# A change to a kernel

A Trainium2 kernel in raw Bass. Each change is traced through the code before it is run; then its result is given, and at the end why.

## The inputs

From the reference program:

~~~python
D_MODEL = 1024
BATCH = 1
SEQ = 512
DEPTH = 2
GRID_W = 64
Q_BLOCK = 128
N_BRANCHES = 4
BRANCH_WIDTH = 256
A_Q_HEADS = 4
A_KV_HEADS = 2
A_HEAD_DIM = 64
ROPE_THETA = 10000.0
SSM_HEADS = 4
SSM_HEAD_DIM = 64
SSM_GROUPS = 2
SSM_STATE = 128
SSM_CONV = 5
SSM_CHUNK = 128
DIFF_HEADS = 4
DIFF_QK_DIM = 32
DIFF_V_DIM = 64
REL_BUCKETS = 32
REL_MAX_DIST = 128
SGU_GROUPS = 4
SGU_GROUP_DIM = 64
SGU_CHUNK = 128
N_EXPERTS = 16
EC_CAPACITY = 2
D_FF_EXPERT = 1024
PLE_DIM = 256
EPS = 1e-6
IN_SIZES = (
    A_Q_HEADS * A_HEAD_DIM, A_KV_HEADS * A_HEAD_DIM, A_KV_HEADS * A_HEAD_DIM,
    SSM_HEADS * SSM_HEAD_DIM, SSM_HEADS * SSM_HEAD_DIM,
    SSM_GROUPS * SSM_STATE, SSM_GROUPS * SSM_STATE, SSM_HEADS, SSM_HEADS,
    DIFF_HEADS * 2 * DIFF_QK_DIM, DIFF_HEADS * 2 * DIFF_QK_DIM, DIFF_HEADS * DIFF_V_DIM,
    2 * SGU_GROUPS * SGU_GROUP_DIM,
)
IN_WIDTH = sum(IN_SIZES)
CONV_CH = SSM_HEADS * SSM_HEAD_DIM + 2 * SSM_GROUPS * SSM_STATE
N_MIXERS = 2
def setup_inputs(seed=0):
    out = dict(first_inputs(seed))
    for name, value in second_inputs(seed + 1).items():
        if name != "x":
            out[name + "_2"] = value
    return out
def setup_inputs(seed=0):
    import zlib
    import numpy as np
    out = dict(_drawn_inputs(seed))
    spreads = {}
    factors = {'g_qnorm': 6.839, 'g_knorm': 6.635, 'd_skip': 2.954, 'g_ple': 3.607, 'ffn_conv_b_2': 2.77}
    for name, (base, spread) in spreads.items():
        noise = np.random.default_rng([zlib.crc32(name.encode()), seed]).standard_normal(out[name].shape)
        drawn = base * np.exp(spread * noise) if base else spread * noise
        out[name] = __import__('jax').numpy.asarray(drawn.astype(out[name].dtype))
    for name, factor in factors.items():
        out[name] = (out[name] * factor).astype(out[name].dtype)
    return out
~~~

## The kernel

This version passes the check below. Parts that the changes do not touch are left out, as marked.

~~~python
import math
from contextlib import ExitStack, contextmanager
import concourse.bass as bass
import numpy as np
from concourse import mybir
F32 = mybir.dt.float32
F32R = mybir.dt.float32r
ALU = mybir.AluOpType
ACT = mybir.ActivationFunctionType
AXX = mybir.AxisListType.X
P = 128
S = 512
D = 1024
TB = S // P
KT = D // P
# ... lines 16 to 36 left out
class Signal:
# ... lines 38 to 41 left out
    def inc(self):
        self.made += 1
        return self.sem, 1
    def dma(self):
        self.made += 16
        return self.sem, 16
    def ge(self, n):
        return self.sem, self.base + n
# ... lines 50 to 57 left out
class Signals:
# ... lines 59 to 68 left out
    def part(self):
        kept = set(self.all)
# ... lines 71 to 87 left out
class Ring:
    def __init__(self, v, ctx, size, raw_slots, at=None):
        nc, sig = v.nc, v.sig
# ... lines 91 to 98 left out
        self.loaded = [sig(f"w_loaded{i}") for i in range(raw_slots)]
        self.hi_made, self.lo_made = sig("w_hi_made"), sig("w_lo_made")
        self.hi_start, self.lo_start = self.hi_made.made, self.lo_made.made
        self.tiles, self.due, self.elems, self.summed = 0, {}, {}, {}
# ... lines 103 to 105 left out
    def lo_ready(self, n):
        return self.lo_made.sem, self.lo_start + n + 1
# ... lines 108 to 113 left out
        for at, src in srcs:
# ... lines 115 to 134 left out
class Dense:
    def __init__(self, v, ctx, tiles, raw_slots=3, banks=None, at=None, ring=None, first_banks=()):
        self.v, self.tiles = v, tiles
        sig = v.sig
        self.ring = ring or Ring(v, ctx, max(t.elems for t in tiles), raw_slots, at)
# ... lines 140 to 146 left out
        summed = sig("group_summed")
        for n in range(len(tiles)):
            self.ring.summed[self.n0 + n] = summed.sem, summed.base + self.first[n + 1]
        banks = banks or v.ps
        self.bank, self.before, last_in = [], [], {}
# ... lines 152 to 176 left out
    def run(self, pool=None, after_load=None, side=None, lead=None, tail=None, following=()):
        v, tiles, first, flat, ring, n0 = self.v, self.tiles, self.first, self.flat, self.ring, self.n0
        act_n, dve_n, count = self.act_n, self.dve_n, len(self.tiles)
        nc, sig = v.nc, v.sig
        summed, act_took, dve_took = sig("group_summed"), sig("act_took"), sig("dve_took")
# ... lines 182 to 212 left out
        def _(act):
# ... lines 214 to 217 left out
            for n, t in enumerate(tiles):
# ... lines 219 to 226 left out
                for i, g in enumerate(t.groups):
                    if side:
                        side.act_mid(act, first[n] + i)
                    if g.act:
                        act.wait_ge(*summed.ge(first[n] + i + 1))
# ... lines 232 to 239 left out
        def _(dve):
# ... lines 241 to 244 left out
            for n, t in enumerate(tiles):
# ... lines 246 to 254 left out
                for i, g in enumerate(t.groups):
# ... lines 256 to 258 left out
                    if g.dve:
                        k = first[n] + i
                        dve.wait_ge(*summed.ge(k + 1))
# ... lines 262 to 282 left out
        def raw_stage(pe):
# ... lines 284 to 293 left out
            pe.wait_ge(*ring.lo_ready(n0))
# ... lines 295 to 313 left out
            pe.wait_ge(*ring.lo_ready(n0 + 1))
# ... lines 315 to 318 left out
            for n in range(2, count):
                pe.wait_ge(*ring.lo_ready(n0 + n))
# ... lines 321 to 358 left out
        def first_tile_by_rows(pe, n):
# ... lines 360 to 369 left out
            if raw:
                pe.wait_ge(*summed.ge(first[n]))
# ... lines 372 to 378 left out
            for i, ins in enumerate(last):
                ins.then_inc(*summed.inc())
        @block.tensor
        def _(pe):
# ... lines 383 to 386 left out
            for n, t in enumerate(() if whole else tiles):
                if lead and n == lead.tile:
                    lead.pe_before_tile(pe)
                pe.wait_ge(*ring.lo_ready(n0 + n))
# ... lines 391 to 403 left out
                for i, g in enumerate(t.groups):
# ... lines 405 to 417 left out
                    last.then_inc(*summed.inc())
# ... lines 419 to 424 left out
        for k, bank in enumerate(self.bank):
            v.bank_taken[id(bank)] = [act_took.ge(act_n[k]), dve_took.ge(dve_n[k])]
        sig.stage_end()
class Norm:
    tile, raw, behind, whole_stage = 0, False, 0, False
    def __init__(self, v, turn, gains, sq, dense=None, groups=None):
        def sig(name):
            return v.sig(f"{name}{turn}")
        self.v, self.gains, self.sq, self.bank = v, gains, sq, v.ps[7]
        self.squares, self.gathered, self.summed, self.rms, self.rstd, self.rows, self.scaled, self.hi_done, self.lo_done = (
            sig(n) for n in Norm.SIGNALS)
# ... lines 436 to 446 left out
    def gathered_to(self, n):
        return self.gathered.sem, self.gathered_before + n
# ... lines 449 to 451 left out
    def gather_squares(self, eng):
        for kt in range(1, 6):
# ... lines 454 to 456 left out
            eng.tensor_tensor(self.sq[:, 0, :], self.sq[:, 0, :], self.sq[:, kt, :], ALU.add).then_inc(*self.gathered.inc())
    def sums(self, pe):
        pe.wait_ge(*self.gathered_to(5))
        for n, kt in enumerate((0, 6, 7)):
# ... lines 461 to 464 left out
        last.then_inc(*self.summed.inc())
    def root_table(self, act):
        act.activation(self.v.unused[:], self.v.ones[:, 0:TB], ACT.Sqrt)
    def root(self, act):
        act.wait_ge(*self.summed.ge(1))
        act.activation(self.v.rms[:], self.bank[:, 0:TB], ACT.Sqrt, scale=1.0 / D, bias=self.v.eps[:, 0:1]).then_inc(*self.rms.inc())
# ... lines 471 to 474 left out
        for tb in range(TB):
# ... lines 476 to 480 left out
    def scale(self, dve):
        v = self.v
        dve.wait_ge(*self.rows.ge(1))
        for kt in range(KT):
# ... lines 485 to 488 left out
        for kt in range(KT):
# ... lines 490 to 492 left out
        kt = self.kt_of.get(k)
# ... lines 494 to 517 left out
        for kt in range(KT):
# ... lines 519 to 523 left out
class RawNorm(Norm):
    raw = True
    def __init__(self, v, turn, gains, sq, dense, groups, at, rows_at, low_at=None):
# ... lines 527 to 534 left out
        self.ring, self.next, self.raw_groups = dense.ring, dense.n0 + 1, [dense.bank[k][:, 0:g.n] for k, g in enumerate(dense.tiles[0].groups)]
# ... lines 536 to 539 left out
    def raw_high(self, act, kt):
        act.wait_ge(*self.added(kt))
        act.activation(self.raw_hi[:, kt, :], self.v.x[:, kt, :], ACT.Copy, scale=self.gains[:, kt:kt + 1]).then_inc(*self.raw_high_done.inc())
# ... lines 543 to 547 left out
        kt = self.kt_of.get(k)
# ... lines 549 to 552 left out
        kt = self.kt_of.get(k)
        if kt is not None and 1 <= kt <= self.rests_in_tail:
            self.raw_rest(dve, kt - 1)
    def gather_from(self, eng, first, end):
        for kt in range(first, end):
# ... lines 558 to 560 left out
            eng.tensor_tensor(self.sq[:, 0, :], self.sq[:, 0, :], self.sq[:, kt, :], ALU.add).then_inc(*self.gathered.inc())
# ... lines 562 to 565 left out
    def sums(self, pe):
        pe.wait_ge(*self.gathered_to(KT - 1))
        for tb in range(TB):
            last = pe.matmul(self.bank[:, tb:tb + 1], self.sq[:, 0, tb * P:(tb + 1) * P], self.v.ones[:, 0:1], start=(tb == 0), stop=(tb == TB - 1))
        last.then_inc(*self.summed.inc())
    def act_start(self, act):
        for kt in range(self.in_tail, KT):
            self.square(act, kt)
        for kt in range(self.in_tail, KT):
# ... lines 575 to 578 left out
        for kt in range(self.rests_in_tail, KT):
# ... lines 580 to 595 left out
        for kt in range(KT):
# ... lines 597 to 612 left out
        kt = self.kt_of.get(k)
# ... lines 614 to 618 left out
class RouterNorm(Norm):
# ... lines 620 to 638 left out
        for tb in range(TB):
# ... lines 640 to 645 left out
        for kt in range(first, end):
# ... lines 647 to 652 left out
        for tb in range(TB):
# ... lines 654 to 661 left out
        kt = self.kt_of.get(k)
# ... lines 663 to 671 left out
    def gather_squares(self, eng):
        total = self.square_of(0)[:]
        for kt in range(1, 7):
# ... lines 675 to 677 left out
            eng.tensor_tensor(total, total, self.square_of(kt)[:], ALU.add).then_inc(*self.gathered.inc())
    def sums(self, pe):
        for n, kt in enumerate((0, 7)):
# ... lines 681 to 683 left out
        last.then_inc(*self.summed.inc())
class StartNorm(Norm):
    def added(self, kt):
        return self.loaded[kt // 2]
    def gather_squares(self, dve):
        for kt in range(1, KT):
# ... lines 690 to 692 left out
            dve.tensor_tensor(self.sq[:, 0, :], self.sq[:, 0, :], self.sq[:, kt, :], ALU.add).then_inc(*self.gathered.inc())
    def sums(self, pe):
        pe.wait_ge(*self.gathered_to(KT - 1))
        for tb in range(TB):
            last = pe.matmul(self.bank[:, tb:tb + 1], self.sq[:, 0, tb * P:(tb + 1) * P], self.v.ones[:, 0:1], start=(tb == 0), stop=(tb == TB - 1))
        last.then_inc(*self.summed.inc())
# ... lines 699 to 710 left out
class DoubleNorm(Norm):
# ... lines 712 to 716 left out
        for tb in range(TB):
# ... lines 718 to 721 left out
        kt = self.kt_of.get(k)
# ... lines 723 to 731 left out
    def roots(self, act):
        v = self.v
        act.wait_ge(*self.summed.ge(1))
        act.activation(v.rms[:], self.sum_of(0), ACT.Sqrt, scale=1.0 / D, bias=v.eps[:, 0:1]).then_inc(*self.rms.inc())
        act.wait_ge(*self.second_sum.ge(1))
        act.activation(v.rms2[:], v.rstd2[:], ACT.Sqrt, scale=1.0 / D, bias=v.eps[:, 0:1]).then_inc(*self.rms.inc())
# ... lines 738 to 747 left out
    def pe_before_tile(self, pe):
        self.part(pe, KT - 1).then_inc(*self.summed.inc())
# ... lines 750 to 755 left out
        for kt in kts:
            dve.scalar_tensor_tensor(out=v.x[:, kt, :], in0=v.x[:, kt, :], scalar=v.gains[:, 48 + kt:49 + kt], in1=v.ps[6][:],
                                     op0=ALU.mult, op1=ALU.mult).then_inc(*self.x_gained.inc())
class RawDoubleNorm(RawNorm, DoubleNorm):
    behind, in_tail, rests_in_tail, sums_row, spread_row = 1, 7, 6, 3, 7
    def tail_pe(self, pe, k):
        kt = self.kt_of.get(k)
# ... lines 763 to 778 left out
    def sums(self, pe):
        self.part(pe, KT - 2)
        self.part(pe, KT - 1).then_inc(*self.summed.inc())
# ... lines 782 to 785 left out
def last_norm(v, norm):
    nc, sig = v.nc, v.sig
    ready, stored = sig("out_ready"), sig("out_stored")
    block = v.block
    @block.sync
    def _(sp):
        for kt in range(KT):
            sp.wait_ge(*ready.ge(kt + 1))
            sp.dma_start(v.out[kt * P:(kt + 1) * P, :], v.x[:, kt, :]).then_inc(*stored.dma())
        sp.wait_ge(*stored.ge(16 * KT))
# ... lines 796 to 802 left out
        for kt in range(KT):
# ... lines 804 to 809 left out
def h_slices(v, kt, c0=0, n=S):
# ... lines 811 to 815 left out
def tokens_out(v, tb, cols, n, act=None, dve=None):
# ... lines 817 to 832 left out
class SmallValues:
# ... lines 834 to 836 left out
    def load(self, sp):
        v = self.v
        sp.dma_start(v.cols[:], v.io["cols"][self.layer, :, :].rearrange("a p c -> p (a c)")).then_inc(*self.cols_loaded.dma())
        sp.dma_start(v.w_router[:, :, 0:16], v.io["w_router"][self.layer, :, :].rearrange("a (k p) e -> p (a k) e", p=P)).then_inc(*self.cols_loaded.dma())
# ... lines 841 to 862 left out
        at = COLS["conv_w"][0]
# ... lines 864 to 870 left out
def start_stage(v, norm, x_loaded):
    nc, sig = v.nc, v.sig
# ... lines 873 to 875 left out
        return nc.alloc_sbuf_tensor_at(name, shape, F32, offset=v.layer_base + at)
    v.rel_wide, onehot, table = place("rel_wide", [P, W], 84 * K), place("bucket_onehot", [32, W], 64 * K), place("rel_table", [32, P], 68 * K)
    tables, loaded, early, made = sig("rel_tables_loaded"), sig("constants_loaded"), sig("norm_constants_loaded"), sig("rel_made")
# ... lines 879 to 881 left out
    def _(sp):
        for i in range(4):
            sp.dma_start(v.x[:, 2 * i:2 * i + 2, :], v.io["x_t"].rearrange("(k p) t -> p k t", p=P)[:, 2 * i:2 * i + 2, :]).then_inc(*x_loaded[i].dma())
        first, second = mixer_first(v)
        v.ring.load(sp, 0, first)
        for dst, src in v.const_loads[2:]:
            sp.dma_start(dst, src).then_inc(*loaded.dma())
        v.ring.load(sp, 1, second)
        sp.wait_ge(*loaded.ge(16 * len(v.const_loads[2:])))
    @block.tensor
    def _(pe):
        pe.wait_ge(*tables.ge(32))
        for i in range(2):
            pe.matmul(v.ps[3 + i][:], table[:], onehot[:, i * S:(i + 1) * S], start=True, stop=True).then_inc(*made.inc())
# ... lines 896 to 898 left out
    def _(act):
        for dst, src in ((table[:], v.io["rel_rep"]), (onehot[:], v.io["c_onehot"])):
            act.dma_start(dst, src).then_inc(*tables.dma())
        for dst, src in v.const_loads[0:2] + [(v.gains[:], v.io["gains"])]:
            act.dma_start(dst, src).then_inc(*early.dma())
        for kt in range(KT):
# ... lines 905 to 921 left out
class MixerWork:
# ... lines 923 to 928 left out
        nc, sig = v.nc, v.sig
        K = 1024
        def place(name, shape, at, dt=F32):
            return nc.alloc_sbuf_tensor_at(v.name(name), shape, dt, offset=v.layer_base + at)
        self.v, self.sig = v, sig
# ... lines 934 to 965 left out
        at = e_at + 8 * K
# ... lines 967 to 1018 left out
        for j, at in enumerate(self.SSM):
# ... lines 1020 to 1022 left out
        for j, at in enumerate(self.SSM):
# ... lines 1024 to 1039 left out
        for k, at in enumerate(self.CONV_GATE):
# ... lines 1041 to 1083 left out
        for j, at in enumerate(self.SSM):
# ... lines 1085 to 1100 left out
        for u, (at, norm, _, _, _) in enumerate(self.DIFF):
            if at == slot:
                self.diff_maxima(dve, u)
        for u, (at, norm, _, _, _) in enumerate(self.DIFF):
            if norm == slot:
                self.diff_normalise(dve, u)
        for u, (at, norm, _, _, out) in enumerate(self.GQA):
# ... lines 1108 to 1132 left out
        for j, at in enumerate(self.SSM):
            if slot == at + 6:
                self.ssm_off(dve, j)
        for j, at in enumerate(self.SSM):
# ... lines 1137 to 1141 left out
        for j, at in enumerate(self.SSM):
# ... lines 1143 to 1149 left out
        sig = self.sig
# ... lines 1151 to 1158 left out
    def roots(self, act, name, n, width, tiles, banks):
        summed, logs, rstd = (self.sig(name + s) for s in ("_summed", "_logs", "_rstd"))
        for i in range(n):
            act.wait_ge(*summed.ge(i + 1))
            act.activation(tiles[i][:], banks[i][:], ACT.Ln, scale=1.0 / width, bias=self.v.eps[:, 0:1]).then_inc(*logs.inc())
        for i in range(n):
            act.wait_ge(*logs.ge(i + 1))
            act.activation(tiles[i][:], tiles[i][:], ACT.Exp, scale=-0.5).then_inc(*rstd.inc())
# ... lines 1167 to 1231 left out
    def diff_exps(self, act, u):
        for r in range(4):
            p = self.probs[u % 3][r][:]
            act.wait_ge(*self.sig("diff_maxed").ge(4 * u + r + 1))
            act.activation(p, p, ACT.Exp, bias=self.nmax[u % 3][:, r:r + 1], scale=-1.0, accum_out=self.total[u % 3][:, r:r + 1]).then_inc(*self.sig("diff_exped").inc())
# ... lines 1237 to 1414 left out
    def dt_exp(self, act):
        act.wait_ge(*self.sig("dt_dve").ge(1))
        act.activation(self.e1[:], self.r1[:], ACT.Exp, scale=-1.0).then_inc(*self.sig("dt_act").inc())
# ... lines 1418 to 1491 left out
        at = 4 * d + 2 * g
# ... lines 1493 to 1526 left out
    def ssm_start_exp(self, act, j):
# ... lines 1528 to 1530 left out
        for i in range(2):
            half = slice(64 * i, 64 * i + 64)
# ... lines 1533 to 1628 left out
def mixer(v, lead, turn):
    nc, sig, layer = v.nc, v.sig, v.layer
# ... lines 1631 to 1693 left out
    loads = ExpertLoads(v)
    def side_loads(sp, n):
        if n == 2 and v.layer.start == 0:
            v.small_values.load(sp)
            sp.wait_ge(*sig("rel_copied").ge(2))
            for h in range(4):
                dst = v.rel_scratch[h:h + 1, :].rearrange("a (p r w) -> (a p) r w", r=4, w=REL_W)
                sp.dma_start(dst, v.rel_wide[32 * h:32 * h + 32, :].unsqueeze(1).to_broadcast([32, 4, REL_W])).then_inc(*v.rel_stored.dma())
        if n == 2:
            sp.dma_start(m.ws[:], v.io["w_spatial_t"][layer, :, :, :].rearrange("a p g t -> p (a g) t")).then_inc(*sig("sgu_tables").dma())
            sp.dma_start(m.bs[:], v.io["b_spatial_r"][layer, :, :, :].rearrange("a p g t -> p (a g) t")).then_inc(*sig("sgu_tables").dma())
        if n == 3:
            sp.wait_ge(v.rel_stored.sem, 64)
            for h in range(4):
                src = v.rel_scratch[h:h + 1, 127:127 + P * (REL_W - 1)].rearrange("a (p w) -> p (a w)", w=REL_W - 1)[:, 0:896]
                sp.dma_start(m.rel[:, h, :], src).then_inc(*sig("rel_loaded").dma())
            sp.dma_start(m.cos[:], v.io["c_cos"]).then_inc(*sig("rope_tables").dma())
            sp.dma_start(m.sin[:], v.io["c_sin"]).then_inc(*sig("rope_tables").dma())
            sp.dma_start(m.strict[:], v.io["c_strict"]).then_inc(*sig("ssm_tables").dma())
        first = n - (len(tiles) - 3)
        if first == -1:
            loads.issue(sp, 5)
        if first == 0:
            sp.wait_ge(*sig("group_summed").ge(gate_groups))
        if first >= 0:
            loads.issue(sp, first)
        if first == 2:
            loads.issue(sp, 4)
# ... lines 1722 to 1725 left out
    dense = Dense(v, None, tiles, banks=v.ps[0:2], ring=v.ring, first_banks=v.ps[5:7] if lead.raw else ())
# ... lines 1727 to 1731 left out
    loads.gates_done, loads.merges_done = sig("group_summed").ge(gate_groups), sig("dve_took").ge(gate_adds)
    after = RouterNorm(v, turn, v.gain("g_moe"), m.gate, m.acc[:, 0, :], dense, range(len(dense.flat) - KT, len(dense.flat)))
    tiles[6].pre_dve = after.gain_router
    loads.router_parts_turned = after.parts_turned.ge(1)
    dense.run(after_load=side_loads, side=m, pool=m.pool, lead=lead, tail=after, following=ple_first(v))
    loads.mixer_products = sig("group_summed").own()
    return loads, after
# ... lines 1739 to 1741 left out
class PleProducts:
    def __init__(self, v):
        self.v, self.ring = v, v.ring
# ... lines 1745 to 1756 stand in the diff
        self.ring.high(act, self.p)
    def rest(self, dve):
        self.ring.rest(dve, self.p)
    def product(self, pe, kt, bank_free=None):
        if kt == 0:
            pe.wait_ge(*self.ring.lo_ready(self.p))
# ... lines 1763 to 1766 left out
        for kc in range(2):
            at = slice(kc * D + kt * P, kc * D + kt * P + P)
            pe.matmul(self.banks[kt][:], w_hi[:, at], p_hi[:, kc, :], start=(kc == 0), stop=False)
            pe.matmul(self.banks[kt][:], w_hi[:, at], p_lo[:, kc, :], start=False, stop=False)
            last = pe.matmul(self.banks[kt][:], w_lo[:, at], p_hi[:, kc, :], start=False, stop=(kc == 1))
        last.then_inc(*self.summed.inc())
    def keep(self, act, kt):
# ... lines 1774 to 1786 stand in the diff
    size = 4 * D * 4
    K = 1024
    places = [v.layer_base, v.layer_base + size, v.h_base, v.layer_base + 2 * size, v.layer_base + 103 * K, v.layer_base + 3 * size, v.h_base + size] + [
        v.ring_base + i * size for i in range(3)]
    return [nc.alloc_sbuf_tensor_at(v.name(f"expert_w{i}"), [P, 4, D], F32, offset=at) for i, at in enumerate(places)]
class ExpertLoads:
    NT, RING, APART, LAST = 12, 10, 3, 95
    def __init__(self, v):
        self.v, self.ring = v, expert_ring(v)
# ... lines 1796 to 1806 left out
    def issue(self, sp, g):
        v = self.v
        pair, n = divmod(g, self.NT)
        m, quarter = divmod(n, 4)
        w = v.io["w_exp_" + ("gate", "up", "down")[m]][v.layer, pair * 2:pair * 2 + 2, quarter * 256:(quarter + 1) * 256, :]
        s = self.landing(g)
        if g == self.LAST:
            for h, s in enumerate((s, self.first_landed)):
                for e in range(2):
                    c = slice(h * S, (h + 1) * S)
                    src = v.io["w_exp_down"][v.layer, pair * 2 + e, quarter * 256:(quarter + 1) * 256, c].rearrange("a (p k) n -> p (a k) n", p=P)
                    sp.dma_start(self.tile(g)[:, 2 * e:2 * e + 2, c], src).then_inc(s.sem, 16)
            return
        sp.dma_start(self.tile(g)[:].rearrange("p (e k) n -> p e (k n)", e=2), w.rearrange("a e (p k) n -> p (a e) (k n)", p=P)).then_inc(s.sem, 16)
# ... lines 1821 to 1825 left out
def moe(v, loads, norm, products, small):
    nc, sig = v.nc, v.sig
    NE, CAP = 16, 64
    NP = NE // 2
    NT, RING = loads.NT, loads.RING
    g_rows = v.gains[:, 72 + 8 * v.layer.start:80 + 8 * v.layer.start]
# ... lines 1832 to 1836 left out
    with ctx:
        def sb(name, shape, dt=F32):
            return ctx.enter_context(nc.sbuf_tensor(v.name(name), shape, dt))
        if v.layer_base > nc.sbuf_base:
            sb("layer_alignment", [P, (v.layer_base - nc.sbuf_base) // 4])
        assert nc.sbuf_base == v.layer_base
        sb("expert_arena", [P, 4, 4 * D])
        xs = sb("xs", [P, TB, D])
# ... lines 1845 to 1847 left out
        onehot = sb("gather", [P, TB, P])
        sb("gather_alignment", [P, 8])
        weight = [sb(f"slot_weight{i}", [P, 1]) for i in range(2)]
        xe = sb("gathered", [P, KT, P])
# ... lines 1852 to 1857 left out
        ye_lo = nc.alloc_sbuf_tensor_at(v.name("expert_out_lo"), [P, KT, P], F32R, offset=hid_at)
        loads.first_tile = nc.alloc_sbuf_tensor_at(v.name("expert_w_first"), [P, 4, D], F32, offset=first_at)
        assert nc.sbuf_base - first_at == 4 * D * 4
        aff_t, chosen = [xe[0:NE, 4 * i:4 * i + 4, :].rearrange("p k s -> p (k s)") for i in range(2)], onehot[0:NE, :, :].rearrange("p b s -> p (b s)")
        x_turned, xs_ready = sig("router_x_turned"), sig("xs_ready")
        logits, shifted, exped, normed, turned, t_copied, slots, slots_turned = (
            sig("router_logits"), sig("router_shifted"), sig("router_exp"), sig("affinity_ready"), sig("affinity_turned"),
            sig("affinity_t_copied"), sig("slots_ready"), sig("slots_turned"))
        used, front = sig("expert_w_used"), sig("expert_front_half")
# ... lines 1867 to 1872 stand in the diff
        base = {s: s.base for s in per}
        def at(s, i, n):
            return s.sem, base[s] + i * per[s] + n
        def scatter_bank(i, k):
# ... lines 1877 to 1879 left out
        def _(sp):
            sp.wait_ge(*loads.merges_done)
            sp.wait_ge(*loads.gates_done)
            loads.issue(sp, 7)
            sp.wait_ge(*loads.router_parts_turned)
# ... lines 1885 to 1896 stand in the diff
            sp.wait_ge(*at(used, 0, NP * NT - 4))
            for n, srcs in enumerate(small.first):
                v.ring.load(sp, v.ring.tiles + n, srcs)
            sp.wait_ge(*at(used, 0, NP * NT - 1))
            products.load(sp, small.products)
        def vector_router(dve):
            order = Order(dve, sig("dve_order"))
            products.rest(dve)
# ... lines 1905 to 1926 left out
        def vector_pick(dve, i):
            if i >= 1:
                dve.wait_ge(*at(oh_turned, i - 1, 1))
            for e in range(2):
                n = 2 * i + e
                ins = dve.tensor_tensor(onehot[:, :, e * 64:(e + 1) * 64], v.iota64[:].unsqueeze(1).to_broadcast([P, TB, 64]),
                                        slot_tok[:, :, n:n + 1].to_broadcast([P, TB, 64]), ALU.is_equal)
            ins.then_inc(oh.sem, 1)
        def vector_weigh(dve, i):
            dve.wait_ge(*at(gathered, i, 2))
            dve.wait_ge(*at(oh, i, 1))
            for e in range(2):
                part, n = onehot[:, :, e * 64:(e + 1) * 64], 2 * i + e
                ins = dve.tensor_tensor(part, part, aff[:, :, n:n + 1].to_broadcast([P, TB, 64]), ALU.mult)
            ins.then_inc(oh_weighed.sem, 1)
        def vector_weight(dve, i):
            dve.wait_ge(*at(oh_turned, i, 1))
            if i == 0:
                dve.wait_ge(*at(used, 0, loads.APART + 1))
# ... lines 1946 to 1977 left out
        def scalar_router(act):
            norm.square(act, KT - 1)
            products.high(act)
# ... lines 1981 to 1986 left out
            for kt in range(KT):
                products.keep(act, kt)
            act.wait_ge(*norm.rstd.ge(1))
# ... lines 1990 to 2000 stand in the diff
            act.wait_ge(*at(h_turned, i, h + 1))
            act.activation(hid_t[:, h * 4:(h + 1) * 4, :], v.ps[2 * h][:].rearrange("p (k s) -> p k s", s=P), ACT.Copy).then_inc(h_taken.sem, 1)
        def scalar_pair(act, i):
            for h in range(2):
                act.wait_ge(*(at(front, i, 1) if h == 0 and i >= 1 else at(used, i, 4)))
                act.activation(in_blocks(act_sb[:, h, :]), apart(v.ps[2 * h]), ACT.Silu).then_inc(g_act.sem, 1)
            for h in range(2):
                scalar_turned(act, i, h)
                if i + 1 < NP:
                    scalar_pick_rows(act, i + 1, h)
        def x_bank(n):
            return (v.ps[2], v.ps[3], v.ps[6], v.ps[0], v.ps[1])[n % 5]
        def tensor_router(pe):
            def turn(n):
                h, tb = divmod(n, TB)
                pe.wait_ge(*(xs_ready.ge(n - 4) if n >= 5 else products.copied.ge((3, 4, 5, 7, 8)[n])))
# ... lines 2017 to 2022 left out
            products.product(pe, 0)
# ... lines 2024 to 2027 left out
            for kt in range(1, KT):
                products.product(pe, kt, products.copied.ge(kt - 5) if kt >= 6 else None)
# ... lines 2030 to 2035 left out
        def tensor_gather(pe, i, q):
            if q == 0:
                pe.wait_ge(*at(oh, i, 1))
            if i >= 1:
                pe.wait_ge(*at(w_ready, i - 1, 1))
            else:
                pe.wait_ge(*xs_ready.ge(TB * (q + 1)))
            for j in range(4):
# ... lines 2044 to 2056 stand in the diff
                    for ee in range(2):
# ... lines 2058 to 2064 stand in the diff
                for q in quarters:
                    mm = products(0, q)
                mm.then_inc(front.sem, 1)
                for q in quarters:
                    products(1, q).then_inc(used.sem, 1)
            else:
                for q in quarters:
                    g = i * NT + 4 * m + q
                    pe.wait_ge(*loads.here(g))
                    mm = products(0, q)
                    if g == loads.LAST:
                        pe.wait_ge(*loads.second_half_here())
                    if q == 3:
                        mm.then_inc(front.sem, 1)
                    products(1, q).then_inc(used.sem, 1)
# ... lines 2080 to 2084 left out
        def tensor_scatter(pe, i, ks):
# ... lines 2086 to 2088 left out
            for k in ks:
                if k == 3:
                    pe.wait_ge(*at(y_ready, i, 2))
                if k >= 4:
                    pe.wait_ge(*at(sc_taken, i, k - 3 if i == NP - 1 else (3, 4, 1, 2)[k - 4]))
                pe.matmul(scatter_bank(i, k)[:], ye_hi[:, k, :], onehot_t[i % 2][:], start=True, stop=False)
# ... lines 2095 to 2105 stand in the diff
            tensor_weights(pe, i, 0, 1, xe, gates)
            if i >= 1:
                tensor_scatter(pe, i - 1, range(4, 8))
                pe.wait_ge(*at(sc_taken, i - 1, 6))
            tensor_weights(pe, i, 1, 0, xe, ups)
            tensor_weights(pe, i, 1, 1, xe, ups)
# ... lines 2112 to 2133 left out
            for i in range(NP):
                scalar_pair(act, i)
            small.root_table(act)
            small.first_high(act)
# ... lines 2138 to 2145 stand in the diff
            s.made += NP * n
        loads.first_landed.made += 48
        for i, s in enumerate(loads.landed):
            s.made += 16 * len(range(i, NP * NT - 1, RING))
        loads.landed[loads.turn(loads.LAST) % RING].made += 16
# ... lines 2151 to 2154 left out
class PleStart(RawNorm):
    whole_stage = True
    def __init__(self, v, turn, products):
        K = 1024
        super().__init__(v, turn, v.gain("g_ple"), v.h_plain, None, None, v.layer_base + 4 * K, v.layer_base + 68 * K, v.layer_base + 48 * K)
        self.products, self.kept = v.nc.alloc_sbuf_tensor_at(v.name("p_products"), [P, KT, S], F32, offset=v.layer_base + 32 * K), products
# ... lines 2161 to 2171 left out
        for kt in (0, 2, 4, 6):
            dve.wait_ge(*self.squared(kt + 2))
            order(dve.tensor_tensor(self.sq[:, kt, :], self.sq[:, kt, :], self.sq[:, kt + 1, :], ALU.add))
        for kt in (0, 4):
            dve.tensor_tensor(self.sq[:, kt, :], self.sq[:, kt, :], self.sq[:, kt + 2, :], ALU.add).then_inc(*self.late_gathered.inc())
    def sums(self, pe):
        for n, kt in enumerate((0, 4)):
# ... lines 2179 to 2181 left out
        last.then_inc(*self.summed.inc())
# ... lines 2183 to 2192 left out
        for kt in range(KT):
            self.raw_high(act, kt)
        for kt in range(KT):
# ... lines 2196 to 2205 left out
        for kt in range(KT):
# ... lines 2207 to 2213 left out
def late_values(v):
    loaded = v.sig("cols_loaded")
    def load(sp, n):
        if n == 2:
            for t, src in ((v.cols2, "cols2"), (v.chunk_tri, "c_chunk_tri"), (v.chunk_mask, "c_chunk_mask")):
                sp.dma_start(t[:], v.io[src]).then_inc(*loaded.dma())
        if n == 3:
            sp.wait_ge(*loaded.ge(48))
    return load
def ple(v, lead, turn, following, next_norm):
    nc, sig, layer = v.nc, v.sig, v.layer
    def place(name, shape, at):
        return nc.alloc_sbuf_tensor_at(v.name(name), shape, F32, offset=v.layer_base + at * 1024)
    products, sq = lead.products, nc.alloc_sbuf_tensor_at(v.name("ple_squares"), [P, KT, S], F32, offset=v.h_base)
    gate = [place(f"ple_gate{i}", [P, S], 20 + 2 * i) for i in range(3)]
    w_gate = v.io["w_ple_gate"][layer, :, :].rearrange("a k n -> (a k) n")
    def gated(kt):
        def take(dve, ps):
            x = v.x[:, kt, :]
            if kt == 0:
                dve.wait_ge(*lead.kept.all_loaded)
# ... lines 2235 to 2244 left out
    after = next_norm(sq, dense, range(KT))
    loads = late_values(v)
    if v.next_small:
        v.next_small.wire(tiles, 1)
        loads = v.next_small.load_at
# ... lines 2250 to 2253 left out
def ffn(v, layer, lead, following, next_norm):
    nc, sig = v.nc, v.sig
# ... lines 2256 to 2259 left out
    with ExitStack() as ctx:
# ... lines 2261 to 2264 left out
        y_hi = [[sb(f"y_hi{i}{b}", F32R) for b in range(2)] for i in range(2)]
# ... lines 2266 to 2277 left out
        gates, vals, downs, hooks = [], [], [], []
# ... lines 2279 to 2330 left out
        after = next_norm(v.h_plain, dense, range(len(dense.flat) - KT, len(dense.flat)))
        dense.run(lead=lead, tail=after, following=following)
        return after
class ForgettingAttention:
    def __init__(self, v, ctx, dense_done):
        nc, sig = v.nc, v.sig
# ... lines 2337 to 2411 left out
    def exps(self, act, u):
        keys = (self.units[u][2] + 1) * P
        for j in range(2):
            p = self.probs[u % 3][j][:, 0:keys]
            act.wait_ge(*self.maxed.ge(2 * u + j + 1))
            act.activation(p, p, ACT.Exp, bias=self.nmax[u % 3][:, j:j + 1], scale=-1.0, accum_out=self.total[u % 3][:, j:j + 1]).then_inc(*self.exped.inc())
# ... lines 2418 to 2426 left out
    def turn(self, pe, u):
        for j in range(2):
            pe.wait_ge(*self.normed.ge(2 * u + j + 1))
            if u >= 1:
                pe.wait_ge(*self.copied.ge(2 * u + j - 1))
# ... lines 2432 to 2434 left out
    def copies(self, act, u):
# ... lines 2436 to 2438 left out
        for j in range(2):
            act.wait_ge(*self.probs_turned.ge(2 * u + j + 1))
            act.activation(self.turned[u % 2][j][:, 0:nk, :], self.t_ps[j][:, 0:nk * P].rearrange("p (k q) -> p k q", q=P), ACT.Copy).then_inc(*self.copied.inc())
    def values(self, pe, u):
        g, b, qb, _, _ = self.units[u]
        pe.wait_ge(*self.copied.ge(2 * u + 2))
# ... lines 2445 to 2463 left out
def fox(v, lead, following, next_norm):
    nc, sig = v.nc, v.sig
# ... lines 2466 to 2469 left out
    with ExitStack() as ctx:
# ... lines 2471 to 2498 left out
        def forget_logs(act):
            act.wait_ge(*f_dve.ge(1))
            act.activation(t[1][:], t[1][:], ACT.Exp, scale=-1.0).then_inc(*f_act.inc())
# ... lines 2502 to 2523 left out
        def forget_rows(sp, n):
            if n == 4:
                sp.wait_ge(*rows_ready.ge(1))
                sp.dma_start(scratch, t[1][:]).then_inc(*rows_out.dma())
                sp.wait_ge(*rows_out.ge(16))
            g = (n - 4) // 3
            if n >= 4 and (n - 4) % 3 == 0 and g < 4:
                if g >= 2:
                    sp.wait_ge(*a.maxed.ge(16 * (g - 1)))
                for i in range(4):
                    h = 4 * g + i
                    sp.dma_start(a.rows[g % 2][:, i, :], scratch[h:h + 1, :].to_broadcast([P, S])).then_inc(*a.rows_in.dma())
        dense = Dense(v, None, tiles, banks=v.ps[0:3], ring=v.ring, first_banks=v.ps[3:5])
        after = next_norm(v.h_plain, dense, range(len(dense.flat) - KT, len(dense.flat)))
        dense.run(after_load=forget_rows, side=a, lead=lead, tail=after, following=following)
        return after
class GatedRecurrence:
    C, NCH = 64, 8
    def __init__(self, v, ctx, dense_done):
        nc, sig = v.nc, v.sig
# ... lines 2544 to 2637 left out
    def exps(self, act, g):
        for i in range(2):
# ... lines 2640 to 2644 left out
            act.activation(self.enb[i][:], self.b_sum[:, i, :], ACT.Exp, scale=-1.0).then_inc(*self.e_ok.inc())
# ... lines 2646 to 2665 left out
        for tb in range(TB):
# ... lines 2667 to 2669 left out
        for tb in range(TB):
# ... lines 2671 to 2716 left out
        for tb in range(TB):
# ... lines 2718 to 2732 left out
    def roots(self, act, g):
        for h in (2 * g, 2 * g + 1):
            act.wait_ge(*self.sum_ok.ge(h + 1))
            act.activation(self.rs[h % 2][:], (self.kt_ps, self.a_ps)[h % 2][:], ACT.Ln, scale=1.0 / P, bias=self.v.eps[:, 0:1]).then_inc(*self.ln_ok.inc())
        for h in (2 * g, 2 * g + 1):
            act.wait_ge(*self.ln_ok.ge(h + 1))
            act.activation(self.rs[h % 2][:], self.rs[h % 2][:], ACT.Exp, scale=-0.5).then_inc(*self.rstd_ok.inc())
    def scale(self, dve, h):
# ... lines 2741 to 2754 left out
    nc, sig = v.nc, v.sig
# ... lines 2756 to 2805 left out
        after = next_norm(v.h_plain, dense, range(len(dense.flat) - KT, len(dense.flat)))
        dense.run(side=r, lead=lead, tail=after, following=following)
        return after
def program(nc, io, out):
# ... lines 2810 to 2812 left out
    def name(n):
        names[n] = names.get(n, 0) + 1
        return f"{n}_{names[n]}"
    v.name = name
    ctx = ExitStack()
    with ctx:
        v.sig = Signals(nc, ctx)
        def sb(n, shape, dt=F32):
            return ctx.enter_context(nc.sbuf_tensor(n, shape, dt))
        v.ps = [ctx.enter_context(nc.psum_tensor(f"bank{i}", [P, S], F32)) for i in range(8)]
# ... lines 2823 to 2829 left out
        v.ring_base = aligned(nc.sbuf_base)
        v.ring = Ring(v, ctx, 8 * 264, 2)
# ... lines 2832 to 2850 left out
        with nc.Block() as v.block:
            with first:
# ... lines 2853 to 2866 left out
                for layer in range(DEPTH):
                    v.layer = slice(layer, layer + 1)
                    if layer == 0:
                        v.small_values = SmallValues(v, 0)
                        with v.sig.part():
                            x_loaded = [v.sig(f"x_loaded{i}") for i in range(4)]
                            lead = StartNorm(v, 0, v.gain("g_mix"), v.h_plain)
                            lead.loaded = [(s.sem, s.made + 16) for s in x_loaded]
                            start_stage(v, lead, x_loaded)
                            v.x_loaded = x_loaded
                    with v.sig.part():
                        loads, norm = mixer(v, lead, 1 - layer % 2)
                    with v.sig.part():
                        products = PleProducts(v)
# ... lines 2881 to 2904 left out
def shape_constants():
# ... lines 2906 to 2922 left out
    half, j = (i % 64) // 32, i % 16
# ... lines 2924 to 2950 left out
        at, wd = COLS[n]
# ... lines 2952 to 2972 left out
        at, wd = COLS2[n]
# ... lines 2974 to 2994 left out
~~~

## The check

Each version is built for the chip and then run in the instruction-level simulator with its race detector on. The run must end, and the outputs must be finite and agree with the reference within bounds. A version can fail by a data race, a semaphore race, a deadlock, NaN or inf, wrong values, a read of memory that it has not written, or a refusal by the build. The simulator fills memory that was never written with NaN and refuses most reads of bytes that still belong to an earlier tile.

## Change 1, to the kernel above

~~~diff
--- before.py
+++ after.py
@@ -1745,12 +1745,14 @@
         self.w, self.p = v.ring.tiles, v.ring.tiles + 1
         v.ring.tiles += 2
         self.summed, self.copied = v.sig("ple_product_summed"), v.sig("ple_product_copied")
-        self.stored, self.loaded = v.sig("ple_product_stored"), v.sig("ple_product_loaded")
-        self.all_summed, self.all_copied, self.all_stored = self.summed.ge(KT), self.copied.ge(KT), self.stored.ge(16 * KT)
+        self.stored, self.late_stored, self.loaded = v.sig("ple_product_stored"), v.sig("ple_product_late_stored"), v.sig("ple_product_loaded")
+        self.all_summed, self.all_copied = self.summed.ge(KT), self.copied.ge(KT)
+        self.half_stored = self.stored.ge(8 * KT), self.late_stored.ge(8 * KT)
         self.all_loaded = self.loaded.ge(16)
         for n in (self.w, self.p):
             self.ring.summed[n] = self.all_summed
-        self.kept = v.nc.alloc_sbuf_tensor_at(v.name("ple_products_kept"), [P, KT, S], F32, offset=v.ring_base)
+        kept = v.nc.alloc_sbuf_tensor_at(v.name("ple_products_kept"), [P, TB, 2, S], F32, offset=v.layer_base + 64 * 1024)
+        self.kept = [kept[:, kt % TB, kt // TB, :] for kt in range(KT)]
         self.out = v.nc.dram_tensor(v.name("ple_products_out"), [P, KT * S], F32, kind="Internal").ap()
         self.banks = [v.ps[i] for i in (0, 1, 2, 3, 6, 7, 0, 1)]
     def high(self, act):
@@ -1774,13 +1776,15 @@
         if kt == 0:
             act.wait_ge(*self.ring.lo_ready(self.p))
         act.wait_ge(*self.summed.ge(kt + 1))
-        act.activation(self.kept[:, kt, :], self.banks[kt][:], ACT.Copy).then_inc(*self.copied.inc())
+        act.activation(self.kept[kt], self.banks[kt][:], ACT.Copy).then_inc(*self.copied.inc())
     def store(self, sp):
         for kt in range(KT):
             sp.wait_ge(*self.copied.ge(kt + 1))
-            sp.dma_start(self.out[:, kt * S:(kt + 1) * S], self.kept[:, kt, :]).then_inc(*self.stored.dma())
+            stored = self.stored if kt < TB else self.late_stored
+            sp.dma_start(self.out[:, kt * S:(kt + 1) * S], self.kept[kt]).then_inc(*stored.dma())
     def load(self, sp, dst):
-        sp.wait_ge(*self.all_stored)
+        for half in self.half_stored:
+            sp.wait_ge(*half)
         sp.dma_start(dst[:], self.out.rearrange("p (k t) -> p k t", k=KT)).then_inc(*self.loaded.dma())
 def expert_ring(v):
     nc = v.nc
@@ -1867,6 +1871,7 @@
         oh, gathered, xe_taken = sig("onehot_made"), sig("rows_gathered"), sig("rows_taken")
         oh_weighed, oh_turned, oh_t_ready, w_ready = sig("onehot_weighed"), sig("onehot_turned"), sig("onehot_t_ready"), sig("slot_weight_ready")
         g_act, h_ready, h_turned, h_taken = sig("gate_silu"), sig("hidden_ready"), sig("hidden_turned"), sig("hidden_t_ready")
+        front_gathered, front_taken = sig("front_rows_gathered"), sig("front_rows_taken")
         y_high, y_ready, sc_sum, sc_taken = sig("expert_out_high"), sig("expert_out_ready"), sig("scatter_sum"), sig("scatter_added")
         per = {used: NT, front: 3, oh: 1, gathered: 2, xe_taken: 2, oh_weighed: 1, oh_turned: 1, oh_t_ready: 1, w_ready: 1, g_act: 2, h_ready: 2,
                h_turned: 2, h_taken: 2, y_high: 2, y_ready: 2, sc_sum: 8, sc_taken: 8}
@@ -1885,12 +1890,12 @@
             loads.issue(sp, 6)
             sp.wait_ge(*loads.mixer_products)
             loads.issue(sp, loads.APART)
+            sp.wait_ge(*v.ring.lo_ready(products.p))
+            loads.issue(sp, 8)
             products.store(sp)
             sp.wait_ge(*products.all_summed)
             for g in (9, 10):
                 loads.issue(sp, g)
-            sp.wait_ge(*products.all_stored)
-            loads.issue(sp, 8)
             for g in range(RING + 1, NP * NT):
                 sp.wait_ge(*at(used, 0, loads.before(g) + 1))
                 loads.issue(sp, g)
@@ -1990,11 +1995,18 @@
             for n in range(8):
                 h, tb = divmod(n, TB)
                 act.wait_ge(*x_turned.ge(n + 1))
+                act.wait_ge(*products.half_stored[n // TB])
                 act.activation(in_blocks(xs[:, tb, h * S:(h + 1) * S]), apart(x_bank(n)), ACT.Copy, scale=v.rstd[:, tb:tb + 1]).then_inc(*xs_ready.inc())
         def scalar_pick_rows(act, i, q):
-            act.wait_ge(*at(gathered, i, q + 1))
+            if i == 0 and q == 0:
+                act.wait_ge(*front_gathered.ge(1))
+            else:
+                act.wait_ge(*at(gathered, i, q + 1))
             for j in range(4):
                 kt = q * 4 + j
+                if i == 0 and q == 0 and j == 2:
+                    last.then_inc(*front_taken.inc())
+                    act.wait_ge(*at(gathered, 0, 1))
                 last = act.activation(xe[:, kt, :], v.ps[4 + q][:, j * P:(j + 1) * P], ACT.Copy, scale=g_rows[:, kt:kt + 1])
             last.then_inc(xe_taken.sem, 1)
         def scalar_turned(act, i, h):
@@ -2044,13 +2056,15 @@
                 kt = q * 4 + j
                 for tb in range(TB):
                     last = pe.matmul(v.ps[4 + q][:, j * P:(j + 1) * P], xs[:, tb, kt * P:(kt + 1) * P], onehot[:, tb, :], start=(tb == 0), stop=(tb == TB - 1))
+                if i == 0 and q == 0 and j == 1:
+                    last.then_inc(*front_gathered.inc())
             last.then_inc(gathered.sem, 1)
         def tensor_pick_scatter(pe, i):
             pe.wait_ge(*at(oh_weighed, i, 1))
             for tb in range(TB):
                 last = pe.transpose(v.ps[4][:, tb * P:(tb + 1) * P], onehot[:, tb, :], v.ident[:])
             last.then_inc(oh_turned.sem, 1)
-        def tensor_weights(pe, i, m, kh, lhs, banks):
+        def tensor_weights(pe, i, m, kh, lhs, banks, quarters=None):
             def products(h, q):
                 w = loads.tile(i * NT + 4 * m + q)
                 for j in range(2):
@@ -2058,7 +2072,7 @@
                         mm = pe.matmul(banks[h][ee * 64:ee * 64 + 64, :], lhs[:, 2 * q + j, ee * 64:ee * 64 + 64],
                                        w[:, 2 * ee + j, h * S:(h + 1) * S], start=(q == 0 and j == 0), stop=(q == 3 and j == 1))
                 return mm
-            quarters = (2 * kh, 2 * kh + 1)
+            quarters = (2 * kh, 2 * kh + 1) if quarters is None else quarters
             if m == 1 and kh == 1 and i < NP - 2:
                 for q in quarters:
                     pe.wait_ge(*loads.here(i * NT + 4 * m + q))
@@ -2095,11 +2109,9 @@
                 pe.matmul(scatter_bank(i, k)[:], ye_lo[:, k, :], onehot_t[i % 2][:], start=False, stop=True).then_inc(sc_sum.sem, 1)
         def tensor_pair(pe, i):
             gates, ups, downs = (v.ps[0], v.ps[2]), (v.ps[1], v.ps[3]), (v.ps[6], v.ps[7])
-            if i == 0:
-                pe.wait_ge(*products.all_copied)
-            pe.wait_ge(*at(xe_taken, i, 1))
-            tensor_weights(pe, i, 0, 0, xe, gates)
             if i >= 1:
+                pe.wait_ge(*at(xe_taken, i, 1))
+                tensor_weights(pe, i, 0, 0, xe, gates)
                 tensor_scatter(pe, i - 1, range(0, 4))
             tensor_pick_scatter(pe, i)
             pe.wait_ge(*at(xe_taken, i, 2))
@@ -2138,8 +2150,14 @@
         @block.tensor
         def _(pe):
             tensor_router(pe)
-            for q in range(2):
-                tensor_gather(pe, 0, q)
+            tensor_gather(pe, 0, 0)
+            pe.wait_ge(*products.all_copied)
+            pe.wait_ge(*xs_ready.ge(8))
+            pe.wait_ge(*front_taken.ge(1))
+            tensor_weights(pe, 0, 0, 0, xe, (v.ps[0], v.ps[2]), (0,))
+            tensor_gather(pe, 0, 1)
+            pe.wait_ge(*at(xe_taken, 0, 1))
+            tensor_weights(pe, 0, 0, 0, xe, (v.ps[0], v.ps[2]), (1,))
             for i in range(NP):
                 tensor_pair(pe, i)
         for s, n in per.items():
~~~

### Trace

1. Hunks in order.
 - `PleProducts.__init__`: `stored` splits into `stored` and `late_stored`; `all_stored` becomes `half_stored`; `kept` moves from `v.ring_base` to `v.layer_base + 64 * 1024` with shape [P, TB, 2, S].
 - `keep`/`store`/`load`: they index the list `self.kept[kt]`, pick a semaphore by `kt < TB`, and wait for both halves.
 - `moe` signals: new `front_gathered`, `front_taken`.
 - SP: tile 8 is issued after `lo_ready(products.p)` and before `store`, instead of after `all_stored`.
 - ACT: `xs` writes wait `half_stored[n // TB]`; `scalar_pick_rows(0, 0)` works in two halves of bank 4.
 - PE `tensor_gather`: an increment after j = 1.
 - `tensor_weights`: a `quarters` argument.
 - `tensor_pair`: for i = 0 the first-gate part is taken out.
 - PE main block: gather 0, quarter 0, gather 1, quarter 1.

2. Where is the new `kept`? `expert_arena` is [P, 4, 4*D] fp32 = 65,536 bytes per partition from `layer_base`, and `xs` follows at +64 KiB, 4*1024*4 = 16,384 bytes. `kept` is 4*2*512*4 = 16,384 bytes at the same place, so it aliases `xs` exactly. Element kt is `kept[:, kt % 4, kt // 4, :]`; the `xs` write n is `xs[:, tb, h*S:(h+1)*S]` with h = n // 4, tb = n % 4. These are the same bytes for kt = n.

3. Is each `xs` write held until the DMA has read those bytes? n = 0 waits `stored` >= 8*8 = 64, which is four DMAs of 16 (kt 0..3). n = 3 waits the same. n = 4 and n = 7 wait `late_stored` >= 64, kt 4..7. A count of all 64 cannot be reached with one of the four DMAs incomplete, so the overwrites are closed by `act.wait_ge(*products.half_stored[n // TB])`.

4. Can that wait deadlock? SP's `store` needs `copied` up to 8, which ACT makes in `for kt in range(KT): products.keep(act, kt)` before the `xs` loop. SP first needs `lo_ready(products.p)`, made by `products.rest(dve)` after `products.high(act)`; ACT's `keep` for kt = 0 waits for the same value. No cycle shows.

5. Are bytes +64 to +80 KiB free of the mixer's data when `keep` first writes? Earlier the first write to `xs` came after `norm.rstd`. Now the first write comes after `lo_ready(self.p)` and `summed` >= 1. PE matmuls complete in order, so mixer matmul reads are over; ACT and DVE queues are FIFO, and `products.rest` stands first in `vector_router`. The places of `m.gate` and `m.acc`, which `RouterNorm` still uses, are in lines left out; no fault can be claimed there.

6. Tile 8: the old `kept` lay at `ring_base` and was written after `lo_ready(self.p)`, while the product matmuls still read high and low parts; those 16 KiB therefore had no reader left after that wait except the stores of `kept`. `kept` is gone from there, so the old `all_stored` wait loses its reason. The exact mapping in `tile(g)` is left out; if tile 8 sits at `ring_base`, the new wait `v.ring.lo_ready(products.p)` covers it. Tiles 9 and 10 still wait `all_summed`.

7. `load`: both halves at 64 mean all eight stores landed, then DRAM is read. Closed by the loop over `self.half_stored`.

8. Semaphore counts in the gather. PE `tensor_gather(0, 0)`: j = 0 and j = 1 each run four matmuls; after j = 1 `front_gathered` becomes 1. After j = 3 `gathered` becomes 1. ACT `scalar_pick_rows(0, 0)`: waits `front_gathered` >= 1, copies j = 0 and 1, the second increments `front_taken`; then waits `gathered` >= 1 and copies j = 2, 3, with `xe_taken` on the last. For q = 1 it takes the else branch, `gathered` >= 2. Each is met by one engine's increment. PE waits `front_taken` only after issuing all of gather 0, so ACT's second wait is satisfiable.

9. What does PE do while ACT copies j = 0? ACT executes `act.activation(xe[:, kt, :], v.ps[4 + q][:, j * P:(j + 1) * P], ...)`: it reads bank 4, columns 0..127, all 128 partitions. PE, with no wait after j = 1, goes on to j = 2 and 3: `pe.matmul(v.ps[4 + q][:, j * P:(j + 1) * P], ...)` writes bank 4, columns 256..511, all 128 partitions. [P, 512] fp32 is 2 KiB, exactly one bank. Is anything ordering these? The only ACT wait before columns 0..255 is `front_gathered`, which fires before j = 2 starts; the only PE wait on ACT is `front_taken`, after j = 3. So eight matmuls are concurrent with the two reads. The Trainium skill's PSUM page states that a TensorE write and a ScalarE read in one bank and quadrant collide even at disjoint columns, are not arbitrated, and return wrong data; the guard must be by bank, not by address. Disjoint columns do not save it.

10. Does the old form have this? It waited `at(gathered, i, q + 1)`, increments on the last matmul of the bank, before any read of it. The overlap is new. The bit clearing by `start` for j = 2 leaves the data of j = 0 and 1 intact, so the values alone would not be disturbed by the flag.

11. `tensor_weights(..., (0,))`: writes banks 0 and 2 from `xe` kt 0 and 1, after `front_taken`. Banks 0 and 2 were last read by ACT in `xs` writes n = 3 and n = 5, covered by `xs_ready.ge(8)`, and in `keep`, covered by `all_copied`. Then gather 1 writes bank 5, and quarter 1 uses kt 2 and 3 after `xe_taken` >= 1. For m = 0, kh = 0 the `front` increment at q == 3 is not touched; `used` still counts one per quarter, in order. Start at q = 0, j = 0 only; gather 1 in between does not touch banks 0 or 2, so the open groups keep their bits.

12. `tensor_pair(0)` now begins with `tensor_pick_scatter`, whose transposes write bank 4; PE passed `xe_taken` >= 1 already, so ACT's reads of bank 4 are done.

13. Weighing: counts, aliasing and lifetimes close on printed lines, except the mixer places of step 5. The split in step 9 leaves ACT reading bank 4 while PE writes it, in every layer's first pair, with eight matmuls against two copies. The forecast is a PSUM bank conflict reported as a data race; the remaining doubt is whether the detector takes disjoint columns of one bank as a conflict.

Verdict before the run: it fails with a data race (chance of passing: 30 in 100).

### Result

The version failed with a data race.

~~~text
PsumBankConflict: PSUM bank conflict (core 0): Activation READ(bank4) and the earlier PE WRITE(bank4) both use PSUM bank 4, partitions 0-31, and nothing orders them: the earlier instruction is PE instruction #2329 and engine Activation is only synchronized with PE instructions through #2321.
Prior Instruction I-5496 :  PE Matmult out=[dt.float32@bank4_set+384:[[512, 128], [1, 128]]] in=[dt.float32@gather_1_set+384:[[512, 128], [1, 128]], dt.float32@xs_1_set+3456:[[4096, 128], [1, 128]]] start_tensor_calc=False stop_tensor_calc=True tile_size=(128, 128) tile_position=(0, 0)  update:S[y_hi]++1
Current Instruction I-5213 : ACT Activation wait:S[exponents_ready]>=9 out=[dt.float32@gathered_1_set:[[1024, 128], [1, 128]]] in=[dt.float32@bank4_set:[[512, 128], [1, 128]], 0, dt.float32@gains_set+72:[[88, 128], [1, 1]], 0] func=ActivationFunctionType.Copy 
~~~

## Trying a fix

Step 9 found this fault. ACT I-5213 copies columns 0..127 of bank 4, synchronized only through PE #2321, the end of j = 1; PE I-5496, #2329, writes `bank4_set+384`, the end of j = 3. PE has to wait for `front_taken` before j = 2.

~~~diff
--- before.py
+++ after.py
@@ -2059,4 +2059,5 @@
                 if i == 0 and q == 0 and j == 1:
                     last.then_inc(*front_gathered.inc())
+                    pe.wait_ge(*front_taken.ge(1))
             last.then_inc(gathered.sem, 1)
         def tensor_pick_scatter(pe, i):
~~~

ACT increments `front_taken` on its second copy, and the wait in front of the two copies is for `front_gathered`, which PE increments before the new wait. Both reads then precede j = 2, ACT reads the rest after `gathered`, and no wait closes a cycle. No count or space changes. The early copies, the quarter order and the new `kept` stay. The remaining risk is a fault behind this one, such as the unprinted place of tile 8 or a mixer tile under `kept`. Chance of passing: 84 in 100.

The patched version passed the check.

The run confirms the cause and the patch, though not on a chip: the wait cures the conflict and keeps the rest of the change. It gives up the overlap of ACT's first two copies with the matmuls of j = 2 and 3. "PE has to wait" is too strong: other banks for one half would also part the two. The later `front_taken` wait in the main block is now redundant. No run tested the other hunks alone.

## Why change 1 failed

The rule is on the Trainium skill's PSUM page: two engines in one bank and quadrant collide even at disjoint columns. Before the change, `act.wait_ge(*at(gathered, i, q + 1))` held every copy out of bank 4 until the gather's last matmul there. By that page a run on a chip in which they overlap ends with status 1004 and mostly wrong data in the read (not run).

The trace in hindsight. The forecast before the first run was right, and step 9 decided it.

One phrase in step 9 is false: "the only PE wait on ACT is `front_taken`". After gather 0, PE also waits `products.all_copied` and `xs_ready.ge(8)`, and gather 0 itself opens with a wait on `xs_ready`; all are raised by ACT. None orders the copies of j = 0 and 1 before the writes of j = 2 and 3, so the finding stands.

Step 6 rests on the left-out `tile(g)` mapping, and step 5 on left-out mixer places. So step 13 is too wide when it says that everything but the mixer places of step 5 closes on printed lines. The result settles step 13's doubt: disjoint columns of one bank are reported. The message does not address steps 5 and 6; the patched version passed with those hunks unaltered.

To carry over. When a semaphore is moved earlier so that ScalarE may read part of a PSUM bank, check that TensorE has no later matmul for the same bank and quadrant still ahead of a wait on that read; disjoint columns do not separate them.
